# A change to a kernel

A Trainium2 kernel in Tile for eight cores. Each change is traced through the code before it is run; then its result is given, and at the end why.

## The inputs

From the reference program:

~~~python
D_MODEL = 1024
BATCH = 1
SEQ = 1024
DEPTH = 2
CHUNK = 64
HEAD_DIM = 64
A_HEADS = 8
A_KV_HEADS = 2
A_GROUP = A_HEADS // A_KV_HEADS
A_WINDOW = 128
A_LEFT_CHUNKS = A_WINDOW // CHUNK - 1
ROPE_THETA = 500000.0
ROT_DIM = HEAD_DIM // 4
B_HEADS = 8
B_LEFT_CHUNKS = 8
MAX_REL = 128
N_REL = 2 * MAX_REL + 1
A_Q = A_HEADS * HEAD_DIM
A_KV = A_KV_HEADS * HEAD_DIM
B_W = B_HEADS * HEAD_DIM
QKV_WIDTH = A_Q + 2 * A_KV + 3 * B_W
MIX_WIDTH = A_Q + B_W
QKV_SPLITS = (A_Q, A_Q + A_KV, A_Q + 2 * A_KV, A_Q + 2 * A_KV + B_W, A_Q + 2 * A_KV + 2 * B_W)
D_FF = 2816
CONV_W = 3
PLE_DIM = 256
EPS = 1e-6
NEG_INF = -1e30
kernel_name = "hybrid_swa_sink_chunk_relpos_convffn_ple"
_drawn_inputs = setup_float32
def setup_float32(seed: int = 0) -> dict:
    key = jax.random.key(0)
    ks = jax.random.split(key, 20)
    f32 = jnp.float32
    nrm = lambda k, shape, scale: jax.random.normal(k, shape, f32) * scale
    gain = lambda k, shape: 1.0 + 0.02 * jax.random.normal(k, shape, f32)
    return {
        "x": nrm(ks[0], (BATCH, SEQ, D_MODEL), 1.0),
        "p": nrm(ks[1], (DEPTH, BATCH, SEQ, PLE_DIM), 1.0),
        "attn_norm": gain(ks[2], (DEPTH, D_MODEL)),
        "w_qkv": nrm(ks[3], (DEPTH, D_MODEL, QKV_WIDTH), D_MODEL ** -0.5),
        "a_q_norm": gain(ks[4], (DEPTH, HEAD_DIM)),
        "a_k_norm": gain(ks[5], (DEPTH, HEAD_DIM)),
        "a_sinks": nrm(ks[6], (DEPTH, A_HEADS), 0.5),
        "b_q_norm": gain(ks[7], (DEPTH, HEAD_DIM)),
        "b_k_norm": gain(ks[8], (DEPTH, HEAD_DIM)),
        "b_rel_bias": nrm(ks[9], (DEPTH, N_REL, B_HEADS), 0.5),
        "w_o": nrm(ks[10], (DEPTH, MIX_WIDTH, D_MODEL), MIX_WIDTH ** -0.5),
        "ffn_norm": gain(ks[11], (DEPTH, D_MODEL)),
        "w_up": nrm(ks[12], (DEPTH, D_MODEL, 2 * D_FF), D_MODEL ** -0.5),
        "conv_w": nrm(ks[13], (DEPTH, CONV_W, 2 * D_FF), CONV_W ** -0.5),
        "conv_b": nrm(ks[14], (DEPTH, 2 * D_FF), 0.02),
        "w_down": nrm(ks[15], (DEPTH, D_FF, D_MODEL), D_FF ** -0.5),
        "ple_norm": gain(ks[16], (DEPTH, D_MODEL)),
        "w_ple_gate": nrm(ks[17], (DEPTH, D_MODEL, D_MODEL), D_MODEL ** -0.5),
        "w_ple_proj": nrm(ks[18], (DEPTH, PLE_DIM, D_MODEL), PLE_DIM ** -0.5),
    }
def setup_float32(seed=0):
    import zlib
    import numpy as np
    out = dict(_drawn_inputs(seed))
    spreads = {}
    factors = {'attn_norm': 8.0,
     'a_q_norm': 8.0,
     'a_k_norm': 8.0,
     'a_sinks': 8.0,
     'b_q_norm': 8.0,
     'b_k_norm': 8.0,
     'ffn_norm': 3.129,
     'conv_b': 3.12,
     'ple_norm': 47.288}
    for name, (base, spread) in spreads.items():
        noise = np.random.default_rng([zlib.crc32(name.encode()), seed]).standard_normal(out[name].shape)
        drawn = base * np.exp(spread * noise) if base else spread * noise
        out[name] = __import__('jax').numpy.asarray(drawn.astype(out[name].dtype))
    for name, factor in factors.items():
        out[name] = (out[name] * factor).astype(out[name].dtype)
    return out
def setup_inputs():
    return {k: jnp.asarray(v).astype(jnp.bfloat16) for k, v in setup_float32(0).items()}
~~~

## The kernel

This version passes the check below. Parts that the changes do not touch are left out, as marked.

~~~python
import numpy as np
import concourse.bass as bass
from concourse import mybir
from concourse.masks import make_identity
BF = mybir.dt.bfloat16
F16 = mybir.dt.float16
F32 = mybir.dt.float32
ALU = mybir.AluOpType
ACTF = mybir.ActivationFunctionType
AX = mybir.AxisListType
EIGHT = ("core_a", "core_b", "hbm")
GROUPS = [list(range(8))]
D = 1024
S = 1024
NT = 8
FF = 2816
FC = 352
QW = 2304
EPS = 1e-6
NEG = -1e30
PIECES = tuple((256 * i, 256) for i in range(4))
HOFF = (0, 768, 512, 1280, 640, 1792)
def input_shard_spec():
    return {
        "p": (None, None, EIGHT, None),
        "a_sinks": (None, EIGHT),
        "b_rel_bias": (None, None, EIGHT),
        "w_down": (None, EIGHT, None),
    }
def rope_tables():
    half = 8
    inv = (500000.0 ** (-np.arange(half, dtype=np.float32) * np.float32(2.0 / 16))).astype(np.float32)
    ang = np.arange(S, dtype=np.float32)[:, None] * inv[None, :]
    c = np.cos(ang.astype(np.float64)).astype(np.float32)
    s = np.sin(ang.astype(np.float64)).astype(np.float32)
    t = np.concatenate([c, c, -s, s], axis=1)
    return np.ascontiguousarray(t.reshape(NT, 128, 32).transpose(1, 0, 2).reshape(128, NT * 32))
def kernel(tc, ins, outs):
    nc = tc.nc
    out = outs[0]
    x, p = ins["x"], ins["p"]
    w_qkv, w_o, w_up, w_down = ins["w_qkv"], ins["w_o"], ins["w_up"], ins["w_down"]
    w_gate, w_proj = ins["w_ple_gate"], ins["w_ple_proj"]
    pid = nc.sync.partition_id()
    kvh = pid // 4
    rope_dram = nc.inline_tensor(rope_tables(), name="rope_tab")
    from contextlib import ExitStack
    es = ExitStack()
    with es:
        cst = es.enter_context(tc.sbuf_pool(name="cst", bufs=1))
        wp = es.enter_context(tc.sbuf_pool(name="wp", bufs=1))
        big = es.enter_context(tc.sbuf_pool(name="big", bufs=1))
        wk = es.enter_context(tc.sbuf_pool(name="wk", bufs=2))
        dr = es.enter_context(tc.tile_pool(name="dr", bufs=1, space=bass.MemoryType.DRAM))
        def load(o, i, eng=None):
            return (eng or nc.sync).dma_start(out=o, in_=i)
        wqkv = [None, None]
        def load_wqkv(l):
            t = wp.tile([128, 8, 384], BF, name="wqkv", tag="wqkv")
            for j, off in enumerate(HOFF):
                o = off + (kvh if j in (2, 4) else pid) * 64
                load(t[:, :, j * 64:(j + 1) * 64],
                     w_qkv[l, :, bass.ds(o, 64)].rearrange("(k p) c -> p k c", p=128))
            wqkv[l] = t
        xown = cst.tile([128, D], BF, name="xown")
        load(xown[:], x[0, bass.ds(pid * 128, 128), :])
        vrow = cst.tile([52, 128], BF, name="vrow")
        vload = lambda j, nm: load(vrow[16 * j:16 * j + 16, :], ins[nm].rearrange("l (k p) -> (l k) p", p=128))
        vload(0, "attn_norm")
        load_wqkv(0)
        warm = cst.tile([128, 1], F32, name="warm")
        nc.vector.memset(warm[:], 0.0)
        nc.scalar.activation(warm[:], warm[:], ACTF.Exp)
        ident = cst.tile([128, 128], BF, name="ident")
        make_identity(nc, ident[:])
        identh = cst.tile([128, 128], F16, name="identh")
        nc.vector.tensor_copy(out=identh[:], in_=ident[:])
        identf = cst.tile([128, 128], F32, name="identf")
        nc.vector.tensor_copy(out=identf[:], in_=ident[:])
        mhalf = cst.tile([128, 8], F32, name="mhalf")
        nc.vector.memset(mhalf[:], -0.5)
        maskA = cst.tile([128, 256], F32, name="maskA")
# ... lines 83 to 86 left out
        gT = cst.tile([128, 52], F32, name="gT")
        sA = []
        for j in range(2):
            sA.append(cst.tile([128, 257], F32, name="sA%d" % j))
        crow = cst.tile([16, FC], BF, name="crow")
        cwT = cst.tile([128, 3, 16], F32, name="cwT")
        weights = {}
        def load_wo(l):
            t = wp.tile([128, 8, D], BF, name="wo", tag="wo")
            for j in range(2):
                load(t[64 * j:64 * j + 64, :, :], w_o[l, 512 * j:512 * j + 512, :].rearrange("(r q) d -> q r d", q=64))
            weights["wo", l] = t
        def load_up(l):
            t = wp.tile([128, 8, 2, FC], BF, name="wup", tag="wup")
            for j in range(2):
                load(t[:, :, j, :], w_up[l, :, bass.ds(pid * FC + j * FF, FC)].rearrange("(k p) c -> p k c", p=128))
            weights["up", l] = t
        def load_down(l):
            t = wp.tile([128, 3, D], BF, name="wdn", tag="wdn")
            load(t[:, 0:2, :], w_down[l, 0:256, :].rearrange("(i q) d -> q i d", q=128))
            load(t[0:96, 2, :], w_down[l, 256:352, :])
            weights["dn", l] = t
        def load_gate(l):
            t = wp.tile([128, 8, D], BF, name="wg", tag="wg")
            for j in range(2):
                load(t[:, 4 * j:4 * j + 4, :], w_gate[l, 512 * j:512 * j + 512, :].rearrange("(k q) d -> q k d", q=128))
            weights["gate", l] = t
        def load_proj(l):
            t = wp.tile([128, 2, D], BF, name="wpj", tag="wpj")
            load(t[:], w_proj[l].rearrange("(k q) d -> q k d", q=128))
            weights["proj", l] = t
            pr = wk.tile([128, 256], BF, name="prow")
            load(pr[:], p[l, 0, :, :])
            weights["p", l] = pr
        h = cst.tile([128, D], F32, name="h")
        def rstd_from(ss_ap, n):
            r = wk.tile([128, 8], F32, name="rstd")
            nc.gpsimd.tensor_tensor(r[:, 0:n], ss_ap, mhalf[:, 0:n], op=ALU.pow)
            return r
        def gather_x():
            xT = wk.tile([128, 8, 128], BF, name="xTo", tag="hT")
            jk = wk.tile([128, D], BF, name="jkx", tag="hn", bufs=1)
            ssx = wk.tile([128, 1], F32, name="ssx", bufs=1)
            nc.scalar.activation(jk[:], xown[:], ACTF.Square, accum_out=ssx[:])
            with tc.psum_pool(name="psx", bufs=1, reuse_waits="tile") as ps:
                for j in range(2):
                    tp = ps.tile([128, 4, 128], BF, name="tpx", tag="tp", bufs=2)
# ... lines 134 to 136 left out
                tpv = ps.tile([128, 16], BF, name="tpv")
# ... lines 138 to 140 left out
            with tc.psum_pool(name="psw", bufs=1, reuse_waits="tile") as ps:
                filler(ps, "w", 1, 9)
            hnT = [big.tile([128, 8, 2, 128], BF, name="ag", tag="ag%d" % c) for c in range(4)]
            with tc.collective(replica_groups=GROUPS, shared_outs=[d[:] for d in hnT] + [sall[:]], sems=5) as cc:
                incs = [cc.remote_dma_broadcast_einops(hnT[c][:], xT[:, 2 * c:2 * c + 2, :], remote_sem=cc.sems[c],
                                                       repeat="R p k t -> S p R k t") for c in range(4)]
                incs.append(cc.remote_dma_broadcast_einops(sall[:], ssx[:], remote_sem=cc.sems[4], repeat="R p f -> S p (R f)"))
                for c in range(4):
                    cc.wait_inc(cc.sems[c], incs[c], acquire=[hnT[c][:]])
                cc.wait_inc(cc.sems[4], incs[4], acquire=[sall[:]])
            whl = big.tile([128, 8, 640], BF, name="whl", tag="psend")
            wv = whl[:, :, 512:640].bitcast(F16)
# ... lines 153 to 160 left out
            prep.extend((whl, wv))
            return hnT
        prep = []
        grow = cst.tile([128, 2, 2, 32], F32, name="grow")
        ropeg = cst.tile([128, 2, NT, 2, 32], F32, name="ropeg")
        nsink = cst.tile([128, 2], F32, name="nsink")
        biasB = [cst.tile([128, 640], F32, name="biasB%d" % l) for l in range(2)]
        scr0 = big.tile([128, 2 * S + 1280], F16, name="scr0", tag="precv")
        hk = [scr0[:, 2 * S + 640 * l:2 * S + 640 * l + 640].bitcast(BF) for l in range(2)]
        sall = cst.tile([128, 8], F32, name="sall")
        def filler(ps, tag, bufs, n):
            if n:
                f = ps.tile([128, 512], F32, name="fill", tag=tag, bufs=bufs)
                for i in range(n):
                    nc.tensor.matmul(f[:], identh[:], fsrc[:], start=True, stop=True)
        fsrc = cst.tile([128, 512], F16, name="fsrc")
        nc.gpsimd.memset(fsrc[:], 0.5)
        rx = cst.tile([128, 8], F32, name="rx")
        ex = cst.tile([128, 8], F32, name="ex")
        gA = cst.tile([128, 8], F32, name="gA")
        def attention(l, hnT, after_setup=None):
            L0 = l == 0
            nh = 2 if L0 else 1
            QT = F32 if L0 else F16
            ysend = big.tile([128, 8, 128], F16, name="ysend", tag="ysend")
            yrecv = big.tile([128, 8, 128], F16, name="yrecv", tag="yrecv")
            with tc.psum_pool(name="psa%d" % l, bufs=1, reuse_waits="tile") as ps, \
                    tc.sbuf_pool(name="pa%d" % l, bufs=2, reuse_waits="tile") as pa, \
                    tc.manual_schedule(engines={mybir.EngineType.PE, mybir.EngineType.Activation,
                                                mybir.EngineType.DVE, mybir.EngineType.Pool}):
                vsb = pa.tile([128, 8, 128], F16, name="vsb", bufs=1)
                if L0:
                    kk = scr0[:, 0:2 * S].rearrange("p (c s) -> p c s", c=2)
                else:
                    kk = big.tile([128, nh, S], F16, name="kk", tag="precv")
# ... lines 196 to 203 left out
                def qkv(j, mid=None):
                    mm = ps.tile([128, 2, 512], F32, name="mm", tag="w", bufs=2)
                    for u in range(2):
                        t = 2 * j + u
                        if u and mid is not None:
                            tqk(mid)
                        hx = lambda k: hnT[k // 2][:, t, k % 2, :]
                        if L0:
                            for k in range(8):
# ... lines 213 to 227 left out
                    sq = pa.tile([128, 2, 256], F32, name="sq", bufs=2)
                    nc.scalar.activation(sq[:], mm[:, :, 0:256], ACTF.Square)
                    qraw = pa.tile([128, 2, 256], F32, name="qraw", bufs=2)
# ... lines 231 to 234 left out
                    s8 = pa.tile([128, 2, 4], F32, name="s8")
                    nc.vector.tensor_reduce(out=s8[:], in_=sq[:].rearrange("p t (h d) -> p t h d", h=4), op=ALU.add, axis=AX.X)
                    s8b = pa.tile([128, 2, 4], F32, name="s8b")
                    nc.vector.tensor_tensor(s8b[:], s8[:], ex[:, 2 * j:2 * j + 2].unsqueeze(2).broadcast_to([128, 2, 4]), op=ALU.add)
                    r8 = pa.tile([128, 8], F32, name="r8")
                    nc.gpsimd.tensor_tensor(r8[:], s8b[:].rearrange("p t h -> p (t h)"), mhalf[:], op=ALU.pow)
                    raw[j] = (qraw, r8)
                def norm(j):
                    qraw, r8 = raw.pop(j)
                    qn = pa.tile([128, 2, 4, 64], QT, name="qn")
# ... lines 245 to 247 left out
                    t1 = pa.tile([128, 2, 2, 16], F32, name="t1")
                    t2 = pa.tile([128, 2, 2, 16], F32, name="t2")
                    rp = lambda c0, c1: rt[:, 2 * j:2 * j + 2, :, c0:c1]
                    eng = nc.gpsimd if j == 3 else nc.vector
                    eng.tensor_tensor(t1[:], qa, rp(0, 16), op=ALU.mult)
# ... lines 253 to 256 left out
                def tqk(j):
                    qn = tqs.pop(j)
                    tq = ps.tile([128, 2, 2, 128], QT, name="tq", tag=("pt0", "pt1", "y", "y")[j], bufs=1)
# ... lines 260 to 262 left out
                    qt = pa.tile([128, nh, 2, 128], F16, name="qt", bufs=4)
                    kc = lambda c: kk[:, c, 256 * j:256 * j + 256].rearrange("p (u t) -> p u t", u=2)
                    gq, gk = gT[:, 48 + 2 * l:49 + 2 * l], gT[:, 49 + 2 * l:50 + 2 * l]
                    nc.scalar.activation(kc(0), tq[:, 1, :, :], ACTF.Copy, scale=gk)
# ... lines 267 to 273 left out
                def geom(t):
                    nb, na = min(t + 1, 5), min(t + 1, 2)
                    return nb, (t + 1 - nb) * 128, nb * 128, na, (t + 1 - na) * 128, 256 - na * 128
                terms = [(0, 0), (1, 0), (0, 1)] if L0 else [(0, 0)]
                nt = len(terms)
                def scoresB(t, withA):
                    qt = qts[t // 2][:, :, t % 2, :]
                    nb, k0, kw, na, ka0, a0 = geom(t)
                    sp = ps.tile([128, 1024], F32, name="sp", tag="w", bufs=2)
                    sa = ps.tile([128, 256], F32, name="sa", tag="tq", bufs=1) if withA else None
                    for i, (u, v) in enumerate([(0, min(kw, 512))] + ([(512, kw)] if kw > 512 else [])):
                        for c, (qc, kc) in enumerate(terms):
                            nc.tensor.matmul(sp[:, u:v], qt[64:128, qc, :], kk[64:128, kc, k0 + u:k0 + v], start=(c == 0), stop=(c == nt - 1))
                            if withA and i == 0:
                                nc.tensor.matmul(sa[:, a0:256], qt[0:64, qc, :], kk[0:64, kc, ka0:ka0 + na * 128], start=(c == 0), stop=(c == nt - 1))
                    sm[t] = (sp, sa) if withA else sp
                def scoresA(t):
                    qt = qts[t // 2][:, :, t % 2, :]
                    nb, k0, kw, na, ka0, a0 = geom(t)
                    sa = ps.tile([128, 256], F32, name="sa", tag="tq", bufs=1)
                    for c, (qc, kc) in enumerate(terms):
                        nc.tensor.matmul(sa[:, a0:256], qt[0:64, qc, :], kk[0:64, kc, ka0:ka0 + na * 128], start=(c == 0), stop=(c == nt - 1))
                    sm[t] = (sm[t], sa)
                def softmax(t):
# ... lines 298 to 302 left out
                    negm = pa.tile([128, 2], F32, name="negm")
                    z = pa.tile([128, 2], F32, name="z", bufs=3)
                    sBs = pa.tile([128, 640], F32, name="sBs")
# ... lines 306 to 310 left out
                    pB = pa.tile([128, 640], F16, name="pB", bufs=3)
                    pA = pa.tile([128, 257], F16, name="pA", bufs=3)
# ... lines 313 to 315 left out
                def diag(t):
                    pB, pA, z = sm[t]
                    dg = pa.tile([128, 2, 128], F16, name="dg", bufs=3)
                    rz = pa.tile([128, 2], F32, name="rz")
                    nc.vector.reciprocal(rz[:], z[:])
                    nc.gpsimd.tensor_tensor(dg[:], identh[:].unsqueeze(1).broadcast_to([128, 2, 128]),
                                            rz[:].unsqueeze(2).broadcast_to([128, 2, 128]), op=ALU.mult)
                    sm[t] = (pB, pA, dg)
                def pt_t(t):
                    nb, k0, kw, na, ka0, a0 = geom(t)
                    pB, pA, dg = sm[t]
                    pts = pa.tile([128, 7, 128], F16, name="pts", bufs=3)
# ... lines 328 to 330 left out
                    for i, (lo, hi) in enumerate(((0, hb), (hb, nb + na))):
                        pt = ps.tile([128, 4, 128], F32, name="pt%d" % i, tag="pt%d" % i, bufs=1)
# ... lines 333 to 340 left out
                def pv(t):
                    nb, k0, kw, na, ka0, a0 = geom(t)
                    pts = sm.pop(t)
                    y = ps.tile([128, 128], F32, name="y", tag="y", bufs=1)
                    for b in range(na):
                        nc.tensor.matmul(y[0:64, :], vsb[:, t + 1 - na + b, 0:64], pts[:, nb + b, :], start=(b == 0), stop=(b == na - 1))
                    for b in range(nb):
                        nc.tensor.matmul(y[64:128, :], vsb[:, t + 1 - nb + b, 64:128], pts[:, b, :], start=(b == 0), stop=(b == nb - 1))
                    nc.scalar.copy(ysend[:, t, :], y[:])
# ... lines 350 to 367 left out
                for it in range(8):
# ... lines 369 to 374 left out
                    if it == 4:
                        tqk(3)
                        filler(ps, "pt1", 1, 4)
                    if not withA:
                        scoresA(it)
                    softmax(it)
                    if it == 0:
                        if not L0:
                            norm(2)
                        filler(ps, "pt1", 1, 5)
                    if it == 1:
                        if not L0:
                            norm(3)
                        tqk(2)
                        filler(ps, "pt1", 1, 5)
                    if it == 2:
                        if L0:
                            norm(3)
                        filler(ps, "y", 1, 4)
                diag(7)
                with tc.collective(replica_groups=GROUPS, shared_outs=[yrecv[:]], sems=1) as cc:
                    pt_t(6)
                    pv(5)
                    pt_t(7)
                    pv(6)
                    pv(7)
                    inc = cc.remote_dma_broadcast_einops(yrecv[:], ysend[:], remote_sem=cc.sems[0], rearrange="R p S t -> S p R t")
                    fold(False, weights["up", l].rearrange("p k j c -> p k (j c)"), 16 + 8 * l)
                    filler(ps, "w", 2, 8)
                    if after_setup is not None:
                        after_setup(ps)
                    cc.wait_inc(cc.sems[0], inc, acquire=[yrecv[:]])
            return yrecv
        def conv_params(ps):
            for i in range(3):
                w = min(128, FC - i * 128)
                tpc = ps.tile([128, 16], BF, name="tpc", tag="tq", bufs=1)
                nc.tensor.transpose(tpc[0:w, :], crow[:, i * 128:i * 128 + w], ident[0:16, 0:16])
                nc.vector.tensor_scalar_mul(out=cwT[0:w, i, 0:16:2], in0=tpc[0:w, 0:16:2], scalar1=0.5)
                nc.vector.tensor_copy(out=cwT[0:w, i, 1:16:2], in_=tpc[0:w, 1:16:2])
        def fold(eng_act, w3, gcol):
            for k in range(8):
                if eng_act:
                    nc.scalar.activation(w3[:, k, :].bitcast(F16), w3[:, k, :], ACTF.Copy, scale=gT[:, gcol + k:gcol + k + 1])
                else:
                    nc.vector.tensor_scalar_mul(out=w3[:, k, :].bitcast(F16), in0=w3[:, k, :], scalar1=gT[:, gcol + k:gcol + k + 1])
        sf = cst.tile([128, 1], F32, name="sf")
        isf = cst.tile([128, 1], F32, name="isf")
        def token1(l, yrecv):
            wo = weights["wo", l]
            ss = wk.tile([128, 4], F32, name="ss4")
            hT = wk.tile([128, 8, 128], F16, name="hT", tag="hT")
            res = [big.tile([128, 8, 2, 128], F16, name="ag", tag="ag%d" % c) for c in range(4)]
            pr, wpj = weights["p", l], weights["proj", l]
            pj = big.tile([128, D], F32, name="pj", tag="pj")
            with tc.psum_pool(name="pso%d" % l, bufs=1, reuse_waits="tile") as ps, \
                    tc.manual_schedule(engines={mybir.EngineType.PE, mybir.EngineType.Activation,
                                                mybir.EngineType.DVE, mybir.EngineType.Pool}), \
                    tc.collective(replica_groups=GROUPS, shared_outs=[d[:] for d in res], sems=4) as cc:
                for i, (c0, n) in enumerate(PIECES):
                    sl = slice(c0, c0 + n)
                    o = ps.tile([128, 512], F32, name="o", tag="o", bufs=3)
# ... lines 437 to 439 left out
                    jk = wk.tile([128, 512], BF, name="jk")
                    nc.scalar.activation(jk[:, 0:n], h[:, sl], ACTF.Square, accum_out=ss[:, i:i + 1])
                s0 = wk.tile([128, 1], F32, name="s0")
                nc.vector.tensor_reduce(out=s0[:], in_=ss[:, 0:3], op=ALU.add, axis=AX.X)
                s1 = wk.tile([128, 1], F32, name="s1")
                nc.vector.tensor_scalar(out=s1[:], in0=s0[:], scalar1=ss[:, 3:4], scalar2=float(D * EPS), op0=ALU.add, op1=ALU.add)
                r = rstd_from(s1[:], 1)
                hn = wk.tile([128, D], F16, name="hn", tag="hn", bufs=1)
                tps = [ps.tile([128, 4, 128], F16, name="tp", tag="tp%d" % (q // 2), bufs=1) if q % 2 == 0 else None for q in range(4)]
                filler(ps, "fill", 1, 10)
                incs = []
                for q in range(4):
                    sl = slice(256 * q, 256 * q + 256)
# ... lines 453 to 456 left out
                for q in range(4):
# ... lines 458 to 461 left out
                    eng(hT[:, 2 * q:2 * q + 2, :], tp[:, 2 * (q % 2):2 * (q % 2) + 2, :])
                    incs.append(cc.remote_dma_broadcast_einops(res[q][:], hT[:, 2 * q:2 * q + 2, :], remote_sem=cc.sems[q],
                                                               repeat="R p k t -> S p R k t"))
                tpp = ps.tile([128, 2, 128], BF, name="tpp", tag="tp0")
                for k in range(2):
                    nc.tensor.transpose(tpp[:, k, :], pr[:, k * 128:(k + 1) * 128], ident[:])
                pT = wk.tile([128, 2, 128], BF, name="pT")
                nc.vector.tensor_copy(out=pT[:], in_=tpp[:])
                nc.vector.tensor_scalar_mul(out=sf[:], in0=r[:, 0:1], scalar1=32.0)
                s2 = wk.tile([128, 1], F32, name="s2")
                nc.vector.tensor_scalar_mul(out=s2[:], in0=r[:, 0:1], scalar1=64.0)
                nc.vector.reciprocal(isf[:], s2[:])
                for j in range(2):
                    sl = slice(512 * j, 512 * j + 512)
                    o = ps.tile([128, 512], F32, name="o", tag="o", bufs=3)
                    for k in range(2):
                        nc.tensor.matmul(o[:], pT[:, k, :], wpj[:, k, sl], start=(k == 0), stop=(k == 1))
                    nc.scalar.mul(pj[:, sl], o[:], 0.5)
                filler(ps, "fill", 1, 5)
                fold(False, weights["gate", l], 32 + 8 * l)
                if l == 0:
                    fold(True, wqkv[1], 8)
                for q in range(4):
                    cc.wait_inc(cc.sems[q], incs[q], acquire=[res[q][:]])
            return res, pj
        def ffn(l, hnT):
            wup, wdn = weights["up", l], weights["dn", l]
            with tc.psum_pool(name="psf%d" % l, bufs=1, reuse_waits="tile") as ps, \
                    tc.sbuf_pool(name="pf%d" % l, bufs=2, reuse_waits="tile") as pf, \
                    tc.manual_schedule(engines={mybir.EngineType.PE, mybir.EngineType.Activation,
                                                mybir.EngineType.DVE, mybir.EngineType.Pool}):
                act = pf.tile([128, 3, S], F16, name="act", bufs=1)
                u16 = []
                for i in range(6):
                    ut = pf.tile([128, 2 + S], F16, name="u16_%d" % i, bufs=1)
                    nc.gpsimd.memset(ut[:, 0:2], 0.0)
                    u16.append(ut)
                order = [(i, part) for i in range(3) for part in range(2)]
                wid = [128, 128, 96]
                hcs = {}
                def mms(i, part, hf, pt, k):
                    w = wid[i]
                    nc.tensor.matmul(pt[0:w, :], wup[:, k, part, i * 128:i * 128 + w].bitcast(F16),
                                     hnT[k // 2][:, 4 * hf:4 * hf + 4, k % 2, :], start=(k == 0), stop=(k == 7))
                def post(i, part, hf, pt):
                    w = wid[i]
                    u = u16[2 * i + part]
                    lo = 512 * hf
                    c = lambda tap: cwT[0:w, i, l * 6 + tap * 2 + part:l * 6 + tap * 2 + part + 1]
                    b = cwT[0:w, i, 12 + l * 2 + part:13 + l * 2 + part]
                    nc.scalar.copy(u[0:w, 2 + lo:2 + lo + 512], pt[0:w, :])
                    h0 = pf.tile([128, 512], F32, name="hc0", bufs=2)
                    nc.scalar.activation(h0[0:w, :], pt[0:w, :], ACTF.Identity, bias=b, scale=c(2))
                    h1 = pf.tile([128, 512], F32, name="hc1", bufs=2)
                    nc.vector.scalar_tensor_tensor(h1[0:w, :], u[0:w, 1 + lo:513 + lo], c(1), h0[0:w, :], op0=ALU.mult, op1=ALU.add)
                    h2 = pf.tile([128, 512], F32 if part else F16, name="hc2_%d" % part, bufs=3)
                    nc.vector.scalar_tensor_tensor(h2[0:w, :], u[0:w, lo:512 + lo], c(0), h1[0:w, :], op0=ALU.mult, op1=ALU.add)
                    hcs[i, part, hf] = h2
                def glu(i, hf):
                    w = wid[i]
                    lo = 512 * hf
                    a2, g2 = hcs.pop((i, 0, hf)), hcs.pop((i, 1, hf))
                    th = pf.tile([128, 512], F32, name="th")
                    nc.scalar.activation(th[0:w, :], g2[0:w, :], ACTF.Tanh, scale=0.5)
                    sg = pf.tile([128, 512], F16, name="sg")
                    nc.vector.scalar_tensor_tensor(sg[0:w, :], th[0:w, :], 1.0, g2[0:w, :], op0=ALU.add, op1=ALU.mult)
                    nc.gpsimd.tensor_tensor(act[0:w, i, lo:lo + 512], sg[0:w, :], a2[0:w, :], op=ALU.mult)
                snd = big.tile([128, 4, 8, 256], F16, name="psend", tag="psend")
                def down(t, d0, nd):
                    pt = ps.tile([128, 512], F32, name="u", tag="u", bufs=8)
                    n = 256 * nd
                    for i in range(3):
                        w = wid[i]
                        nc.tensor.matmul(pt[:, 0:n], act[0:w, i, t * 128:(t + 1) * 128], wdn[0:w, i, 256 * d0:256 * d0 + n], start=(i == 0), stop=(i == 2))
                    dst, src = snd[:, d0:d0 + nd, t, :], pt[:, 0:n].rearrange("p (d f) -> p d f", d=nd)
                    if (t + d0 // 2) % 2 == 0:
                        nc.scalar.copy(dst, src)
                    else:
                        nc.vector.tensor_copy(out=dst, in_=src)
                seq = [(*key, 0) for key in order] + [(*key, 1) for key in order]
                first = seq[:3]
                pts = {key: ps.tile([128, 512], F32, name="u", tag="u", bufs=8) for key in first}
                for k in range(8):
                    for key in first:
                        mms(*key, pts[key], k)
                pend = []
                for key in seq:
                    (i, part, hf) = key
                    if key in pts:
                        pt = pts[key]
                    else:
                        pt = ps.tile([128, 512], F32, name="u", tag="u", bufs=8)
                        for k in range(8):
                            mms(i, part, hf, pt, k)
                    post(i, part, hf, pt)
                    if part == 0 and pend:
                        glu(*pend.pop())
                    if part == 1:
                        pend.append((i, hf))
                recv = big.tile([128, 4, 8, 256], F16, name="precv", tag="precv")
                with tc.collective(replica_groups=GROUPS, shared_outs=[recv[:]], sems=4) as cc:
                    for t in range(2):
                        for dh in range(2):
                            down(t, 2 * dh, 2)
                    glu(*pend.pop())
                    for t in range(2, 4):
                        for dh in range(2):
                            down(t, 2 * dh, 2)
                    incs = []
                    for dh in range(4):
                        for t in range(4, 8):
                            down(t, dh, 1)
                        incs.append(cc.remote_dma_broadcast_einops(recv[:, dh], snd[:, dh], remote_sem=cc.sems[dh],
                                                                   rearrange="R p S f -> S p R f"))
                    for dh in range(4):
                        cc.wait_inc(cc.sems[dh], incs[dh], acquire=[recv[:, dh]])
            return recv
        def token2(l, recv, pj):
            wg = weights["gate", l]
            ss = wk.tile([128, 4], F32, name="ss4")
            ss4 = wk.tile([128, 4], F32, name="ss4b")
            hT = wk.tile([128, 8, 128], F16, name="hT", tag="hT")
            hT2 = wk.tile([128, 8, 128], F16, name="hT", tag="hT")
            if l == 0:
                res = [big.tile([128, 8, 2, 128], F16, name="ag", tag="ag%d" % c) for c in range(4)]
                mv = wk.tile([128, 1], F32, name="mv")
            else:
                oall = big.tile([128, 4, 8, 256], BF, name="oall", tag="psend")
                res = [oall[:, c] for c in range(4)]
                obs = [big.tile([128, 256], BF, name="ob", tag="ob%d" % c) for c in range(4)]
            with tc.psum_pool(name="psg%d" % l, bufs=1, reuse_waits="tile") as ps, \
                    tc.manual_schedule(engines={mybir.EngineType.PE, mybir.EngineType.Activation,
                                                mybir.EngineType.DVE, mybir.EngineType.Pool}), ExitStack() as cst_:
                cc = cst_.enter_context(tc.collective(replica_groups=GROUPS, shared_outs=([d[:] for d in res] + [sall[:]]) if l == 0 else [oall[:]],
                                                      sems=5 - l))
                filler(ps, "o", 2, 5)
                gs = [ps.tile([128, 256], F32, name="g", tag="g%d" % q, bufs=1) for q in range(4)]
                hss = {}
                def red(i):
                    c0, n = PIECES[i]
                    sl = slice(c0, c0 + n)
                    o = ps.tile([128, 512], F32, name="o", tag="o", bufs=2)
                    for r in range(8):
                        nc.tensor.matmul(o[:, 0:n], identh[:], recv[:, i, r, :], start=(r == 0), stop=(r == 7))
                    nc.vector.tensor_tensor(h[:, sl], o[:, 0:n], h[:, sl], op=ALU.add)
                    hs = wk.tile([128, 256], F16, name="hs", bufs=4)
                    nc.vector.tensor_scalar_mul(out=hs[:], in0=h[:, sl], scalar1=sf[:, 0:1])
                    hss[i] = hs
                def sqr(i):
                    c0, n = PIECES[i]
                    jk = wk.tile([128, 512], BF, name="jk")
                    nc.scalar.activation(jk[:, 0:n], h[:, c0:c0 + n], ACTF.Square, accum_out=ss[:, i:i + 1])
                def trp(i):
                    c0, n = PIECES[i]
                    hs = hss[i]
                    tp = ps.tile([128, 4, 128], F16, name="tp", tag="tp", bufs=2)
                    for k in range(n // 128):
                        nc.tensor.transpose(tp[:, k, :], hs[:, k * 128:k * 128 + 128], identh[:])
                    nc.scalar.copy(hT[:, c0 // 128:(c0 + n) // 128, :], tp[:, 0:n // 128, :])
                def gate(ks, q):
                    for k in ks:
                        nc.tensor.matmul(gs[q][:], hT[:, k, :], wg[:, k, 256 * q:256 * q + 256].bitcast(F16), start=(k == 0), stop=(k == 7))
                red(0)
                red(1)
                trp(0)
                sqr(0)
                red(2)
                trp(1)
                sqr(1)
                for q in range(4):
                    gate(range(0, 2), q)
                red(3)
                trp(2)
                sqr(2)
                for q in range(4):
                    gate(range(2, 4), q)
                trp(3)
                sqr(3)
                s0 = wk.tile([128, 1], F32, name="s0")
                nc.vector.tensor_reduce(out=s0[:], in_=ss[:, 0:3], op=ALU.add, axis=AX.X)
                s1 = wk.tile([128, 1], F32, name="s1")
                nc.vector.tensor_scalar(out=s1[:], in0=s0[:], scalar1=ss[:, 3:4], scalar2=float(D * EPS), op0=ALU.add, op1=ALU.add)
                r = rstd_from(s1[:], 1)
                fac = wk.tile([128, 1], F32, name="fac")
                nc.vector.tensor_tensor(fac[:], r[:, 0:1], isf[:], op=ALU.mult)
                if l == 0:
                    sn = wk.tile([128, 1], F32, name="sn")
                    nc.vector.tensor_scalar_mul(out=sn[:], in0=r[:, 0:1], scalar1=32.0)
                    sn2 = wk.tile([128, 1], F32, name="sn2")
                    nc.vector.tensor_tensor(sn2[:], sn[:], sn[:], op=ALU.mult)
                for q in range(4):
                    gate(range(4, 8), q)
                filler(ps, "o", 2, 5 if l == 0 else 0)
                incs = []
                ths = []
                for q in range(4):
                    th = wk.tile([128, 256], F32, name="thg", bufs=4)
                    nc.scalar.activation(th[:], gs[q][:], ACTF.Tanh, scale=fac[:, 0:1])
                    ths.append(th)
                for q in range(4):
                    sl = slice(256 * q, 256 * q + 256)
                    pg = wk.tile([128, 256], F32, name="pg")
                    nc.vector.scalar_tensor_tensor(pg[:], ths[q][:], 1.0, pj[:, sl], op0=ALU.add, op1=ALU.mult)
                    if l == 0:
                        nc.vector.tensor_tensor(h[:, sl], h[:, sl], pg[:], op=ALU.add)
                        hs = wk.tile([128, 256], F16, name="hs", bufs=4)
                        nc.vector.tensor_scalar_mul(out=hs[:], in0=h[:, sl], scalar1=sn[:, 0:1])
                        tp = ps.tile([128, 4, 128], F16, name="tp", tag="tp", bufs=2)
                        for k in range(2):
                            nc.tensor.transpose(tp[:, k, :], hs[:, k * 128:k * 128 + 128], identh[:])
                        nc.scalar.copy(hT2[:, 2 * q:2 * q + 2, :], tp[:, 0:2, :])
                        filler(ps, "o", 2, 3)
                        jk = wk.tile([128, 512], BF, name="jk")
                        nc.scalar.activation(jk[:, 0:256], h[:, sl], ACTF.Square, accum_out=ss4[:, q:q + 1])
                        incs.append(cc.remote_dma_broadcast_einops(res[q][:], hT2[:, 2 * q:2 * q + 2, :], remote_sem=cc.sems[q],
                                                                   repeat="R p k t -> S p R k t"))
                    else:
                        nc.vector.tensor_tensor(obs[q][:], h[:, sl], pg[:], op=ALU.add)
                        incs.append(cc.remote_dma_broadcast_einops(res[q], obs[q][:], remote_sem=cc.sems[q], repeat="R p f -> S p R f"))
                if l == 0:
                    sh = wk.tile([128, 1], F32, name="sh")
                    nc.vector.tensor_reduce(out=sh[:], in_=ss4[:], op=ALU.add, axis=AX.X)
                    nc.vector.scalar_tensor_tensor(mv[:], sh[:], float(D * EPS), sn2[:], op0=ALU.add, op1=ALU.mult)
                    incs.append(cc.remote_dma_broadcast_einops(sall[:], mv[:], remote_sem=cc.sems[4], repeat="R p f -> S p (R f)"))
                    filler(ps, "o", 2, 8)
                for q in range(4):
                    cc.wait_inc(cc.sems[q], incs[q], acquire=[res[q][:] if l == 0 else res[q]])
                if l == 0:
                    cc.wait_inc(cc.sems[4], incs[4], acquire=[sall[:]])
            if l == 0:
                return res
            for q in range(4):
                load(out[0].rearrange("(r q) d -> q r d", q=128)[:, :, 256 * q:256 * q + 256], res[q])
        def load_rest(l, hnT):
            for c in range(4):
                last = load(gdram[4 * l + c:4 * l + c + 1, :], hnT[c][0:1, 0, 0, 0:8].bitcast(BF) if l else hnT[c][0:1, 0, 0, 0:8])
            with tc.issue_after(last.ins):
                load_wo(l)
                if l == 0:
                    load(crow[0:12, :], ins["conv_w"].rearrange("l t (q c) -> (l t q) c", q=2)[:, bass.ds(pid * FC, FC)])
                    load(crow[12:16, :], ins["conv_b"].rearrange("l (q c) -> (l q) c", q=2)[:, bass.ds(pid * FC, FC)])
                load_up(l)
                load_down(l)
                load_proj(l)
                load_gate(l)
        gdram = dr.tile([8, 8], BF, name="gdram")
        hnT = gather_x()
        vrow2 = cst.tile([36, 128], BF, name="vrow2")
        for j, c in enumerate("qk"):
            for i, ab in enumerate("ab"):
                load(vrow2[32 + j:35 + j:2, 64 * i:64 * i + 64], ins["%s_%s_norm" % (ab, c)][:, :])
        for j, nm in enumerate(("ffn_norm", "ple_norm")):
            load(vrow2[16 * j:16 * j + 16, :], ins[nm].rearrange("l (k p) -> (l k) p", p=128))
        rope = cst.tile([128, NT, 32], F32, name="rope")
        load(rope[:], rope_dram[:, :].rearrange("p (t c) -> p t c", t=NT))
        graw = cst.tile([128, 2, 2, 16], BF, name="graw")
        for j, c in enumerate("qk"):
            load(graw[:, :, j, :], ins["a_%s_norm" % c][:, 0:16].unsqueeze(0).broadcast_to([128, 2, 16]))
        sink = cst.tile([128, 2], BF, name="sink")
        load(sink[:], ins["a_sinks"].rearrange("l h -> h l").broadcast_to([128, 2]))
        erow = cst.tile([1, 2, 768], BF, name="erow")
        trow = cst.tile([1, 2, 257], BF, name="trow")
        load(trow[:], ins["b_rel_bias"].rearrange("l r h -> h l r"))
        edram = dr.tile([2, 768], BF, name="edram")
        def consts1(ps):
            nc.vector.tensor_copy(out=erow[:, :, 0:256], in_=trow[:, :, 1:257])
            nc.vector.tensor_copy(out=erow[:, :, 256:768], in_=trow[:, :, 256:257].broadcast_to([1, 2, 512]))
            load(edram[:].rearrange("l m -> (l m)").unsqueeze(0), erow[:].rearrange("o l m -> o (l m)"))
            for l in range(2):
                e = edram[:]
                load(hk[l], bass.AP(e.tensor, e.offset + l * 768, [[1, 128], [1, 640]]))
            msx = cst.tile([128, 8], F32, name="msx")
            nc.vector.tensor_scalar(out=msx[:], in0=sall[:], scalar1=1.0 / D, scalar2=EPS, op0=ALU.mult, op1=ALU.add)
            nc.gpsimd.tensor_tensor(rx[:], msx[:], mhalf[:], op=ALU.pow)
            nc.vector.tensor_scalar_mul(out=ex[:], in0=msx[:], scalar1=64.0 * EPS)
            for j, m in enumerate((1.0, 8.0)):
                for (d0, d1, s0) in ((0, 16, 0), (16, 24, 8), (24, 32, 0)):
                    nc.vector.tensor_scalar_mul(out=grow[:, :, j, d0:d1], in0=graw[:, :, j, s0:s0 + d1 - d0], scalar1=m)
            for l in range(2):
                for j in range(2):
                    nc.vector.tensor_tensor(ropeg[:, l, :, j, :], rope[:], grow[:, l, j, :].unsqueeze(1).broadcast_to([128, NT, 32]), op=ALU.mult)
        def consts2(ps):
            nc.vector.tensor_scalar_mul(out=nsink[:], in0=sink[:], scalar1=-1.0)
            for j in range(2):
                nc.gpsimd.tensor_copy(out=sA[j][:, 256:257], in_=nsink[:, 0:1])
            tpv = ps.tile([128, 36], BF, name="tpv2", tag="y", bufs=1)
            nc.tensor.transpose(tpv[:], vrow2[:], ident[0:36, 0:36])
            nc.vector.tensor_scalar_mul(out=gT[:, 16:48], in0=tpv[:, 0:32], scalar1=32.0)
            nc.vector.tensor_copy(out=gT[:, 48:52:2], in_=tpv[:, 32:36:2])
            nc.vector.tensor_scalar_mul(out=gT[:, 49:52:2], in0=tpv[:, 33:36:2], scalar1=8.0)
            nc.vector.memset(gT[0:16, 48:52], 1.0)
        def consts3():
            for l in range(2):
                bb = biasB[l]
                hap = hk[l]
                rev = bass.AP(hap.tensor, hap.offset + 639, [list(hap.ap[0]), [-1, 640]])
                nc.vector.tensor_copy(out=bb[:], in_=rev)
                nc.vector.memset(bb[64:128, 0:64], NEG)
                nc.vector.memset(bb[0:64, 576:640], NEG)
        for l in range(2):
            load_rest(l, hnT)
            yrecv = attention(l, hnT, conv_params if l == 0 else None)
            if l == 0:
                load_wqkv(1)
            hnTf, pj = token1(l, yrecv)
            recv = ffn(l, hnTf)
            hnT = token2(l, recv, pj)
~~~

## The check

Each version is built for the chip and then run in the instruction-level simulator with its race detector on. The run must end, and the outputs must be finite and agree with the reference within bounds. A version can fail by a data race, a semaphore race, a deadlock, NaN or inf, wrong values, a read of memory that it has not written, or a refusal by the build. The simulator fills memory that was never written with NaN and refuses most reads of bytes that still belong to an earlier tile. Tile gives a tile its slot at its first write; tiles of one tag take their slots in the order in which the code first writes them, while other ready work may be reordered; a deadlock over slots is found when the kernel is built.

## Change 1, to the kernel above

~~~diff
--- before.py
+++ after.py
@@ -2,6 +2,7 @@
 import concourse.bass as bass
 from concourse import mybir
 from concourse.masks import make_identity
+from concourse.libnrt import get_dma_mask_from_physical, logical_to_physical_core_id, CoreAddress
 BF = mybir.dt.bfloat16
 F16 = mybir.dt.float16
 F32 = mybir.dt.float32
@@ -576,6 +577,20 @@
                     for dh in range(4):
                         cc.wait_inc(cc.sems[dh], incs[dh], acquire=[recv[:, dh]])
             return recv
+        def gather_to_rank0(cc, srcs, dsts):
+            for arm in tc.SwitchCoreId([mybir.EngineType.Pool, mybir.EngineType.SP], n=128):
+                rank = arm.logical % 8
+                route = lambda r: (logical_to_physical_core_id(arm.logical - rank + r, 0))
+                root = route(0)
+                to = CoreAddress.from_physical(root)
+                mask = get_dma_mask_from_physical(arm.pa.phys, root)
+                for q in range(4):
+                    cc.remote_dma(dsts[q][:, rank, :], srcs[q][:], remote_sem=cc.sems[q], pid=to.pnc, routing_id=to.rid, dma_engine_mask=mask)
+                if rank == 0:
+                    total = sum(get_dma_mask_from_physical(route(r), root).bit_count() for r in range(8))
+                    for q in range(4):
+                        cc.wait_inc(cc.sems[q], total, acquire=[dsts[q]])
+                        load(out[0].rearrange("(r q) d -> q r d", q=128)[:, :, 256 * q:256 * q + 256], dsts[q])
         def token2(l, recv, pj):
             wg = weights["gate", l]
             ss = wk.tile([128, 4], F32, name="ss4")
@@ -670,28 +685,27 @@
                         for k in range(2):
                             nc.tensor.transpose(tp[:, k, :], hs[:, k * 128:k * 128 + 128], identh[:])
                         nc.scalar.copy(hT2[:, 2 * q:2 * q + 2, :], tp[:, 0:2, :])
-                        filler(ps, "o", 2, 3)
+                        if q == 0:
+                            filler(ps, "o", 2, 3)
                         jk = wk.tile([128, 512], BF, name="jk")
                         nc.scalar.activation(jk[:, 0:256], h[:, sl], ACTF.Square, accum_out=ss4[:, q:q + 1])
                         incs.append(cc.remote_dma_broadcast_einops(res[q][:], hT2[:, 2 * q:2 * q + 2, :], remote_sem=cc.sems[q],
                                                                    repeat="R p k t -> S p R k t"))
                     else:
                         nc.vector.tensor_tensor(obs[q][:], h[:, sl], pg[:], op=ALU.add)
-                        incs.append(cc.remote_dma_broadcast_einops(res[q], obs[q][:], remote_sem=cc.sems[q], repeat="R p f -> S p R f"))
                 if l == 0:
                     sh = wk.tile([128, 1], F32, name="sh")
                     nc.vector.tensor_reduce(out=sh[:], in_=ss4[:], op=ALU.add, axis=AX.X)
                     nc.vector.scalar_tensor_tensor(mv[:], sh[:], float(D * EPS), sn2[:], op0=ALU.add, op1=ALU.mult)
                     incs.append(cc.remote_dma_broadcast_einops(sall[:], mv[:], remote_sem=cc.sems[4], repeat="R p f -> S p (R f)"))
-                    filler(ps, "o", 2, 8)
-                for q in range(4):
-                    cc.wait_inc(cc.sems[q], incs[q], acquire=[res[q][:] if l == 0 else res[q]])
+                    filler(ps, "o", 2, 4)
                 if l == 0:
+                    for q in range(4):
+                        cc.wait_inc(cc.sems[q], incs[q], acquire=[res[q][:]])
                     cc.wait_inc(cc.sems[4], incs[4], acquire=[sall[:]])
-            if l == 0:
-                return res
-            for q in range(4):
-                load(out[0].rearrange("(r q) d -> q r d", q=128)[:, :, 256 * q:256 * q + 256], res[q])
+                else:
+                    gather_to_rank0(cc, obs, res)
+            return res
         def load_rest(l, hnT):
             for c in range(4):
                 last = load(gdram[4 * l + c:4 * l + c + 1, :], hnT[c][0:1, 0, 0, 0:8].bitcast(BF) if l else hnT[c][0:1, 0, 0, 0:8])
~~~

### Trace

1. The diff, hunk by hunk.
 - Import: three address and mask helpers.
 - New `gather_to_rank0`: a `tc.SwitchCoreId` with 128 arms on Pool and SP. Each arm makes four `cc.remote_dma` calls from `obs[q]` to `oall[:, q, rank, :]` on `cc.sems[q]`. Rank 0 arms also do four `wait_inc` and four stores to `out`.
 - Layer 0 of `token2`: the filler of 3 matmuls runs only at `q == 0`; the later filler falls from 8 to 4 (PSUM tag "o").
 - Layer 1: the broadcast of `obs[q]` goes, as do the common waits and the stores on all cores. `gather_to_rank0(cc, obs, res)` replaces them.
 - `return res` now serves both layers.

2. Fillers in layer 0. Tag "o" has two slots of [128, 512] F32, one 2 KiB bank each. The pool holds g0 to g3 (four), "o" (two) and "tp" (two): eight banks, as before. Every filler matmul has `start=True, stop=True` and nobody reads `f`. At q = 0 a filler tile is written; at q = 1, 2, 3 none. The last filler writes one more tile. Does any result depend on the missing ones? The `tp` tiles have their own tag, and `nc.scalar.copy(hT2[...], tp[...])` depends on the transposes alone. The removal changes PE activity only, which the Trainium skill ties to the clock and not to values.

3. Layer 0 waits. Five increments are appended, `incs[0..3]` for `res[q]` and `incs[4]` for `sall`. The four waits now stand under `if l == 0`, followed by `cc.wait_inc(cc.sems[4], incs[4], acquire=[sall[:]])`. Order, counts and acquired buffers match the old text. `res` reaches `load_rest(1, hnT)` and `attention` unchanged.

4. Shapes and legality of the layer 1 sends. `oall` is [128, 4, 8, 256] BF, so `res[q] = oall[:, q]` is [128, 8, 256]. `dsts[q][:, rank, :]` is [128, 256], 512 bytes per partition, at byte (q*8 + rank)*512.
 - Rank 0, q = 0: bytes 0 to 511.
 - Rank 3, q = 1: 11*512 = 5632 to 6143.
 - Rank 7, q = 3: 31*512 = 15872 to 16383, the end of the 16 KiB row.
 The source `obs[q][:]` is [128, 256] BF. Both sides are SBUF, their dtypes agree and the partitions are in dim 0. The 32 destination blocks at the root are disjoint, so no two senders write the same byte.

5. Does every rank's `oall` block get its token order right? Formerly the broadcast with `repeat="R p f -> S p R f"` put sender R into row R. Now `rank = arm.logical % 8` picks the row. Loading used `x[0, bass.ds(pid * 128, 128), :]`, so rows must follow `pid`. The group is `list(range(8))`; with cores numbered from a multiple of 8, `arm.logical % 8` is the place in the group. For arm 0, rank = 0 and root = logical 0. For arm 11, rank = 3 and `route(0)` takes logical 8. For arm 127, rank = 7 and the root is logical 120. The store `"(r q) d -> q r d"` then puts row r at tokens 128*r onward, as before.

6. Semaphore values. For each q the root receives one remote DMA from each of eight ranks, itself included. Could `total` miss the actual sum? A sender uses `mask = get_dma_mask_from_physical(arm.pa.phys, root)`. The root sums `get_dma_mask_from_physical(route(r), root).bit_count()` over r = 0..7. For the same r the arguments name the same pair if `arm.pa.phys` is the physical id that `logical_to_physical_core_id` gives, which the names indicate. The total thus counts one increment per engine in each mask. The Trainium skill says each participating engine's last descriptor is a strongly ordered +1, landing after that engine's data, and that only the full count means all data has landed. The wait is for the sum over all senders, so no subset can meet it. That closes the mixture of increments too: every sender gives `sems[q]` one transfer only, and q = 0..3 use four separate semaphores. `sems=5 - l` gives exactly four in layer 1.

7. Deadlock between arms. In a rank 0 arm the loop issues its four sends first and only then reaches `cc.wait_inc(cc.sems[q], total, ...)`. The other seven arms contain no wait on `cc.sems`. Their sends depend on `obs[q]`, written by DVE, and on the destination being ready, which the collective declares by `shared_outs=[oall[:]]`. Nothing they need comes from the root's stores. There is no circular wait.

8. Sources and destination slots. `obs[q]` is written by `nc.vector.tensor_tensor(obs[q][:], h[:, sl], pg[:], op=ALU.add)` for all four q before `gather_to_rank0` is called. No later write touches `obs`, so a send cannot be overtaken by a local overwrite. `oall` occupies tag "psend", whose earlier tile is `snd`. Might a remote write arrive while the root still sends from `snd`? Every such write is inside the collective with `oall` in `shared_outs`, so the readiness of its slot is declared as in the passing code. The new `remote_dma` stands in the same context.

9. Removed waits on seven cores. Ranks 1 to 7 lose the `wait_inc` calls and also the stores that read `oall`. Does any reader remain there? `return res` gives the value to `hnT`, but the loop ends at l = 1 and nothing reads it. On the root each store follows `cc.wait_inc(cc.sems[q], total, acquire=[dsts[q]])` of the same q, which acquires exactly the [128, 8, 256] that it reads. The four stores cover columns 0 to 255 through 768 to 1023 of all 1024 rows.

10. Engines in the switch. The switch names Pool and SP. `load` defaults to `nc.sync`, which is SP, so the stores fit. `cc.remote_dma` is issued within the two named engines, if like the collective instructions it is Pool's; the printed lines do not show this. No DVE, ACT or PE instruction stands in an arm. No DMA transpose is printed near these remote writes, so the Trainium skill's warning about crossbar transposes and remote writes does not apply.

11. Which `out` counts? Formerly all eight cores wrote the full result; now only rank 0 does. If the check compares the `out` of every core, seven of them stay unwritten. The printed lines give a spec for inputs only, and the check speaks of "the outputs" without naming a core. The full result does exist on rank 0. This point stays open and is the largest doubt.

12. Weighing. Parts left out (gather_x, norm, pt_t, qkv, softmax, token1, tqk) are not altered. No certain fault was found. The riskiest new access is the root's read of `oall` after writes from eight cores; `cc.wait_inc(cc.sems[q], total, acquire=[dsts[q]])` closes it with the sum of all masks. What remains is whether one core's output suffices and whether the switch is accepted inside the collective. The forecast is a pass with moderate confidence.

Verdict before the run: it passes the check (chance of passing: 66 in 100).

### Result

The version passed the check.

## Why change 1 passed

A near version read memory that it had not written, or went out of bounds:

~~~text
concourse.bass_interp.WorkerFailure: Worker process crashed during simulation: 6 (exit code 1), 8 (exit code 1)
Worker 6 raised RuntimeError: Attempt to read data for sbuf tensor oall_2851 (id: 459) accessed memory that's potentially conflicting with
- psend_2490 (line 530, id: 407)
(The other workers' errors are in this exception's `raised`, and on stderr.)
~~~

From that version to this one:

~~~diff
--- before.py
+++ after.py
@@ -579,5 +579,5 @@
             return recv
         def gather_to_rank0(cc, srcs, dsts):
-            for arm in tc.SwitchCoreId([mybir.EngineType.Pool], n=128):
+            for arm in tc.SwitchCoreId([mybir.EngineType.Pool, mybir.EngineType.SP], n=128):
                 rank = arm.logical % 8
                 route = lambda r: (logical_to_physical_core_id(arm.logical - rank + r, 0))
@@ -591,4 +591,5 @@
                     for q in range(4):
                         cc.wait_inc(cc.sems[q], total, acquire=[dsts[q]])
+                        load(out[0].rearrange("(r q) d -> q r d", q=128)[:, :, 256 * q:256 * q + 256], dsts[q])
         def token2(l, recv, pj):
             wg = weights["gate", l]
@@ -705,8 +706,5 @@
                 else:
                     gather_to_rank0(cc, obs, res)
-            if l == 0:
-                return res
-            for q in range(4):
-                load(out[0].rearrange("(r q) d -> q r d", q=128)[:, :, 256 * q:256 * q + 256], res[q])
+            return res
         def load_rest(l, hnT):
             for c in range(4):
~~~

The riskiest access is the store that reads `oall` at the root after eight cores have written it remotely. In this version it stands in the rank 0 arm, directly after `cc.wait_inc(cc.sems[q], total, acquire=[dsts[q]])`, and `load(...)` there reads the same `dsts[q]`. The rule comes from the tools' settled facts: `wait_inc` executes nothing by default; it makes this core's later accesses to the acquired buffer wait for the announced count, and a dependent inside an arm waits for that arm's count. So each store waits for `total`, the engine counts of all eight senders.

The near version kept the four stores after the switch, where every core ran them. A core of another rank announces and acquires nothing in its own arm and receives no block, since every send goes to `route(0)`. A reader after the join waits for the largest count over the arms, but the join pads the arms that announced less up to it, so on such a core the stores were let through with no data behind the count. Its `oall` therefore still held the earlier `psend` tile's bytes. The message fits this, though it prints no ranks: workers 6 and 8 crashed, and worker 6 read `oall_2851` where it conflicts with `psend_2490`. Moving the `load` under `if rank == 0`, and naming SP in the switch so that the SP queue can issue it there, leaves the other seven ranks with no reader of `oall`.

On a chip. No chip run of this version is shown, and a pass in the simulator leaves that open.

The trace in hindsight. The forecast was right. Step 9 decided it: the stores left the other seven ranks, and each root store follows the acquire of the same `dsts[q]`. Recounted: block ends 511, 6143 and 16383, eight PSUM banks and `sems=5 - l` = 4 all hold. Step 7 is false where it says a root arm "reaches `cc.wait_inc(cc.sems[q], total, ...)`" as though it could block: by default that call executes nothing; the stores wait for the count, and so does the end of the kernel. Its finding of no cycle stands. Steps 6 (`arm.pa.phys`) and 10 (sends being Pool's) rested on guesses. The pass settles for the checker the doubts of steps 10, 11 and 12: the sends are accepted in a switch over Pool and SP, the switch is accepted inside the collective, and one core's `out` suffices.

To carry over. When a broadcast becomes a gather to one core, check that every reader of the gathered buffer runs on that core only, after its acquire, as it does here in that core's arm; a reader left after the join with no core condition also runs on cores that received nothing.
